# A change to a kernel

A Trainium2 kernel in raw Bass. Each change is traced through the code before it is run; then its result is given, and at the end why.

## The inputs

From the reference program:

~~~python
D_MODEL = 2048
BATCH = 1
SEQ = 256
DEPTH = 1
CHUNK = 64
N_META = 16
Q_BLOCK = 128
N_BRANCH = 2
BRANCH_WIDTH = D_MODEL // 2
HD_A = 128
H_A = BRANCH_WIDTH // HD_A
KV_A = H_A // 2
ROT_A = HD_A // 4
H_IDX = D_MODEL // 128
D_IDX = 64
ROT_IDX = D_IDX // 4
TOPK_MAX = 256
DK_B = 128
H_B = BRANCH_WIDTH // DK_B
DV_B = BRANCH_WIDTH // H_B
ROPE_THETA = 500000.0
EPS = 1e-6
SPLIT_SIZES = (H_A * HD_A, KV_A * HD_A, KV_A * HD_A, BRANCH_WIDTH,
               H_IDX * D_IDX, D_IDX, H_IDX,
               H_B * DK_B, H_B * DK_B, H_B * DV_B, BRANCH_WIDTH,
               N_BRANCH * D_MODEL)
N_IN = sum(SPLIT_SIZES)
GRID_W = 64
HEAD_DIM = 128
N_Q_HEADS = 8
N_KV_HEADS = 2
Q_PER_KV = N_Q_HEADS // N_KV_HEADS
ATTN_W = N_Q_HEADS * HEAD_DIM
KV_W = N_KV_HEADS * HEAD_DIM
ROPE_THETA_2 = 10000.0
HYENA_W = D_MODEL - ATTN_W
HYENA_GROUPS = 8
HYENA_ORDER = 2
SHORT_TAPS = 3
FILTER_EMB = 33
FILTER_HIDDEN = 64
DECAY_TARGET = 1e-2
FAST_DECAY_PCT = 0.3
def setup_inputs(seed=0):
    out = dict(first_inputs(seed))
    for name, value in second_inputs(seed + 1).items():
        if name != "x":
            out[name + "_2"] = value
    return out
def setup_inputs(seed=0):
    import zlib
    import numpy as np
    out = dict(_drawn_inputs(seed))
    spreads = {}
    factors = {'hgrn_lb_logits': 8.0,
     'norm_g': 3.246,
     'q_norm_g': 8.0,
     'k_norm_g': 8.0,
     'idx_k_norm_g': 5.973,
     'hgrn_out_norm_g': 17.35,
     'b_gate_2': 64.0,
     'hy_conv_b_2': 52.792,
     'flt_b1_2': 64.0,
     'flt_b2_2': 64.0,
     'flt_b3_2': 64.0,
     'flt_freq_2': 64.0,
     'q_norm_g_2': 37.091,
     'k_norm_g_2': 28.661,
     'mix_norm_g_2': 2.901,
     'flt_w1_2': 8.0,
     'flt_w2_2': 8.0,
     'flt_w3_2': 8.0,
     'flt_w4_2': 8.0,
     'ffn_norm_g_2': 8.0}
    for name, (base, spread) in spreads.items():
        noise = np.random.default_rng([zlib.crc32(name.encode()), seed]).standard_normal(out[name].shape)
        drawn = base * np.exp(spread * noise) if base else spread * noise
        out[name] = __import__('jax').numpy.asarray(drawn.astype(out[name].dtype))
    for name, factor in factors.items():
        out[name] = (out[name] * factor).astype(out[name].dtype)
    return out
~~~

## The kernel

This version passes the check below. Parts that the changes do not touch are left out, as marked.

~~~python
import math
from contextlib import ExitStack
import numpy as np
import concourse.bass as bass
from concourse import mybir
F32 = mybir.dt.float32
F32R = mybir.dt.float32r
I32 = mybir.dt.int32
ALU = mybir.AluOpType
ACT = mybir.ActivationFunctionType
AX_X = mybir.AxisListType.X
P = 128
D = 2048
T = 256
NT = T // P
META = 16
TM = META + T
KEYS = ((0, 72), (72, 72), (144, 128))
KT = D // P
W = 512
EPS = 1e-6
BW = D // 2
BKT = BW // P
HA, KVA, HD = 8, 4, 128
HI, DI = 16, 64
TOPK = 64
CHUNK = 64
ROT_A, ROT_I = HD // 4, DI // 4
THETA_1, THETA_2 = 500000.0, 10000.0
HB = 8
N_FIRST, N_STAGES, N_CONSTS, N_LATER = 2, 19, 7, 5
LEVELS = 7
C_QA, C_KA, C_VA, C_ZA, C_QI, C_KI = 0, 1024, 1536, 2048, 3072, 4096
C_WI, C_QB, C_FB, C_IB, C_ZB, C_GATES = 4160, 4176, 5200, 6224, 7248, 8272
HQ2, HKV2 = 8, 2
U_W = 3 * BW
PROJ2_W = U_W + BW + 2 * HKV2 * HD
FEATS, HID = 33, 64
D_FF = 5632
FKT = D_FF // P
GRID_W = 64
NEG, TAKEN, BIG = -2.0e38, -3.0e38, 1.0e30
ROUND = 12582912.0
PI_1 = 3.140625
PI_2 = float((np.array([math.pi - PI_1], np.float32).view(np.uint32) & np.uint32(0xFFFFF000)).view(np.float32)[0])
PI_3 = float(np.float32(math.pi - PI_1 - PI_2))
def hybrid_layers(nc, a, out):
    ctx = ExitStack()
    with ctx:
        base = 4224
        spot = [base]
        def at(name, shape, dt, offset):
            return nc.alloc_sbuf_tensor_at(name, shape, dt, offset=offset)
        def place(name, shape, dt=F32):
            t = at(name, shape, dt, spot[0])
            spot[0] += -(-4 * int(np.prod(shape[1:])) // 32) * 32
            return t
# ... lines 58 to 66 stand in the diff
        vec_a = place("vec_a", [P, 96])
        vec_b = place("vec_b", [P, 74])
        vec_c = place("vec_c", [P, 37])
        g_q = place("g_q", [P, HD])
        g_k = place("g_k", [P, HD])
        g_i = place("g_i", [P, DI])
        g_o = place("g_o", [P, HD])
        g_q2 = place("g_q2", [P, HD])
        g_k2 = place("g_k2", [P, HD])
        rope_a = place("rope_a", [P, NT, 2, ROT_A // 2])
        rope_am = place("rope_am", [META, 2, ROT_A // 2])
        rope_i = place("rope_i", [P, NT + 1, 2, ROT_I // 2])
        rope_2 = place("rope_2", [P, NT, 2, 2, 32])
        masks_at = spot[0]
        masks = place("masks", [P, LEVELS + 1, P], I32)
        ones = place("ones", [P, 1])
        ms = place("ms", [P, 16])
        rt = place("rt", [P, 16])
        rs = place("rs", [P, 16])
        nw = place("nw", [P, 16])
        rx = place("rx", [P, 4])
        sm = place("sm", [P, 3, 4])
        lb = place("lb", [P, 3, HB])
        feat_sum = place("feat_sum", [P, P])
        w1_hi = place("w1_hi", [P, FEATS + 1], F32R)
# ... lines 92 to 97 stand in the diff
        rope_q = place("rope_q", [P, NT, 4, ROT_A // 2])
        rope_k = place("rope_k", [P, NT, 4, ROT_A // 2])
# ... lines 100 to 110 stand in the diff
        hf_lo = at("hf_lo", [P, KT - 2, T], F32R, f_at + 18 * KB + LINE)
        assert f_at + 32 * KB + LINE <= x1_at
        hm_hi = at("hm_hi", [P, KT, T], F32R, f_at + 64)
        hm_lo = at("hm_lo", [P, KT, T], F32R, f_at + 64 + 16 * KB)
        y_hi = at("y_hi", [P, 2, BKT, T], F32R, y0 + 64)
        y_lo = at("y_lo", [P, 2, BKT, T], F32R, y0 + 16 * KB + 64)
        kw_raw = at("kw_raw", [P, KT, DI + HI], F32, y0)
        kw_hi = at("kw_hi", [P, KT, DI + HI], F32R, y0 + 5 * KB)
# ... lines 119 to 125 stand in the diff
        stage_a = at("stage_a", [96, P], F32, d0 + 40 * KB)
        stage_b = at("stage_b", [74, P], F32, d0 + 41 * KB)
        stage_c = at("stage_c", [37, P], F32, d0 + 42 * KB)
        z = at("z", [P, NT, D], F32, d0)
        sq = at("sq", [P, W], F32, x1_at + 13 * KB)
        v = at("v", [P, len(KEYS), KVA * HD], F32, d0 + 16 * KB)
        fbt = at("fbt", [P, HB, TM], F32, d0 + 21 * KB + 512)
        ib = at("ib", [P, NT, BW], F32, d0 + 30 * KB)
        ibm = at("ibm", [META, BW], F32, d0 + 38 * KB)
        FM_SLOTS = 3
        ibt = at("ibt", [P, FM_SLOTS, TM], F32, d0 + 42 * KB)
        kvt = at("kvt", [P, FM_SLOTS, TM], F32, d0 + 34 * KB)
        dg = at("dg", [P, TM], F32, d0 + 31 * KB)
        onesq = at("onesq", [P, P], F32, d0 + 33 * KB)
        qb = at("qb", [P, NT, BW], F32, d0 + 46 * KB)
        qa = at("qa", [P, NT, HA * HD], F32, d0 + 22 * KB)
        oa = at("oa", [P, NT, HA * HD], F32, d0 + 22 * KB)
        ka = at("ka", [P, NT, KVA * HD], F32, d0 + 38 * KB)
        kam = at("kam", [META, KVA * HD], F32, d0 + 54 * KB)
        qi = at("qi", [P, NT, HI * DI], F32, d0 + 46 * KB)
# ... lines 146 to 165 stand in the diff
        hq = at("hq", [P, 4, T], F32, g0 + 3 * 4352)
        ql = at("ql", [P, 4, T], F32, g0 + 3 * 4352 + 4096)
        kl = at("kl", [P, 4, T], F32, g0 + 3 * 4352 + 2 * 4096)
        attn = at("attn", [P, NT, 4, P], F32, g0 + 3 * 4352 + 3 * 4096)
        state = at("state", [P, 4, P], F32, g0 + 3 * 4352 + 4 * 4096)
        klm = at("klm", [P, 4, META], F32, g0 + 3 * 4352 + 4 * 4096 + 2048)
        kd = at("kd", [P, 4, P], F32, d0 + 16 * KB)
        kdm = at("kdm", [META, 4, P], F32, d0 + 18 * KB)
        merged = at("merged", [P, NT, D], F32, d0 + 22 * KB)
        sg = at("sg", [P, 2, NT, W], F32, d0 + 38 * KB)
        sg_early = at("sg_early", [P, 2, 2, NT, W], F32, x1_at)
        mt = at("mt", [P, NT, W], F32, d0 + 46 * KB)
        junk2 = at("junk2", [P, D], F32, h_at)
        x1t_hi0 = at("x1t_hi0", [P, 4, T], F32R, d0 - LINE)
        x1t_lo0 = at("x1t_lo0", [P, 4, T], F32R, d0 + 4 * KB - LINE + 64)
        x1t = at("x1t", [P, 3, 2, 4, T], F32R, d0 + 8 * KB)
        filt = at("filt", [P, 2, 4, W], F32, d0 + 60 * KB)
        f_arg = at("f_arg", [P, P], F32, d0)
        f_n = at("f_n", [P, P], F32, d0 + 512)
        f_m = at("f_m", [P, P], F32, d0 + 1024)
        f_r = at("f_r", [P, P], F32, d0 + 1536)
        f_h = at("f_h", [P, P], F32, d0 + 2048)
        f_w2 = at("f_w2", [P, P], F32, d0 + 2560)
        f_w3 = at("f_w3", [P, P], F32, d0 + 3072)
        f_w4 = at("f_w4", [P, 2 * BW], F32, d0 + 4 * KB)
        decay = at("decay", [P, NT, BW], F32, d0 + 12 * KB)
        taps = at("taps", [P, 2, NT, BW], F32, d0 + 20 * KB)
        absd = at("absd", [P, 2, NT, BW], F32, d0 + 36 * KB)
        t_cos = at("t_cos", [P, 2, P], F32, d0 + 76 * KB)
# ... lines 195 to 201 stand in the diff
        uq = at("uq", [P, 2, NT, W], F32, h_at + 8 * KB)
        zt = at("zt", [P, NT, BW], F32, h_at + 8 * KB)
        sq2 = at("sq2", [P, W], F32, h_at + 16 * KB)
        u = at("u", [P, 2, 2, T], F32, d0 + 32 * KB)
        dgm = at("dgm", [P, T], F32, d0 + 46 * KB)
        onesm = at("onesm", [P, P], F32, d0 + 47 * KB)
        ukv = at("ukv", [P, NT, W], F32, d0 + 40 * KB)
        kt2 = at("kt2", [P, HKV2, T], F32, d0 + 44 * KB)
        p2 = at("p2", [P, 2, 2, T], F32, d0 + 46 * KB)
        pt2 = at("pt2", [P, 2, 2, NT, P], F32, d0 + 50 * KB)
        spec = at("spec", [P, 4, W], F32, d0 + 48 * KB)
# ... lines 213 to 219 stand in the diff
        mt2 = at("mt2", [P, 4, T], F32, h_at + 16 * KB)
        hid = at("hid", [P, FKT, T], F32, d0)
        hid_junk = at("hid_junk", [P, D], F32, d0)
        st_hi = at("st_hi", [P, 2, 4, T], F32R, d0 + 44 * KB + 64)
        st_lo = at("st_lo", [P, 2, 4, T], F32R, d0 + 52 * KB + 64)
        gact = at("gact", [P, 4, T], F32, d0 + 60 * KB + LINE)
        hact = at("hact", [P, 4, T], F32, d0 + 64 * KB + LINE)
        dg2 = at("dg2", [P, T], F32, d0 + 68 * KB + LINE)
        onesq2 = at("onesq2", [P, P], F32, d0 + 70 * KB)
        zf = at("zf", [P, 3, 3, P], F32, x1_at)
        prod = at("prod", [P, 3, P], F32, x1_at + 4608)
        rest = at("rest", [P, 3, P], F32, x1_at + 6144)
        part = at("part", [P, 3, P], F32, x1_at + 7680)
        names = ["total", "shift", "lost", "lost2"]
        gp = {n: at(n, [P, P], F32, x1_at + 9216 + 512 * i) for i, n in enumerate(names)}
        ps = [ctx.enter_context(nc.psum_tensor(f"ps{i}", [P, W], F32)) for i in range(8)]
        def sem(name):
            return ctx.enter_context(nc.semaphore(name))
        consts_in = sem("consts_in")
        later_in = sem("later_in")
        stages_in = sem("stages_in")
        squared = sem("squared")
        rs_ready = sem("rs_ready")
        turn_lo = sem("turn_lo")
        turn_hi = sem("turn_hi")
        turn_done = sem("turn_done")
        kw_stage = sem("kw_stage")
        kw_in = sem("kw_in")
        first_in = sem("first_in")
        x_in = [sem(f"x_in{c}") for c in range(4)]
        meta_in = sem("meta_in")
        meta_stage = sem("meta_stage")
        raw_first = sem("raw_first")
        first_hi = sem("first_hi")
        first_lo = sem("first_lo")
        warm_ready = sem("warm_ready")
        raw_in = [sem(f"raw_in{s}") for s in range(4)]
        split_hi = sem("split_hi")
        split_lo = sem("split_lo")
        half_done = sem("half_done")
        chunk_kept = sem("chunk_kept")
        dg_ready = sem("dg_ready")
        rsb_prod = sem("rsb_prod")
# ... lines 263 to 398 left out
        CHUNKS2 = [U_W, U_W + W, U_W + BW] + [W * i for i in U_ORDER]
# ... lines 400 to 430 left out
        H_BANK = [2 + k % 6 for k in range(KT)]
        IDX_AT = QI_AT[1] + 7
        IDX_UNITS = [(0, list(range(e + 6 * u, min(e + 6 * u + 6, HI), 2))) for u in range(3) for e in range(2)] \
            + [(1, [h]) for h in range(HI)]
# ... lines 435 to 455 left out
        assert HG_AT[0] >= ZB_AT + 4 and TOP_AT[1] + 8 < ATT_AT + 2 * HA and HG_END[1] + 10 <= 8 * Q_P1
# ... lines 457 to 517 left out
        def _(sp):
# ... lines 519 to 545 left out
            sp.dma_start(kw_raw[:, :, :], tile_rows(w_in, 0, D, slice(C_KI, C_KI + DI + HI))).then_inc(kw_in, 16)
            def load_halves(q, w, c0):
                for s in range(4):
                    sp.wait_ge(split_lo, 8 * q + 2 * s - 6)
                    sp.dma_start(raw[:, s, :, :].rearrange("p k (e n) -> p (k e) n", e=2),
                                 tile_rows(w, (s % 2) * BW, BW, slice(c0 + (s // 2) * T, c0 + (s // 2) * T + T))
# ... lines 552 to 568 left out
            def load_branches2(j):
                for s in range(4):
# ... lines 571 to 573 left out
                    sp.dma_start(raw[:, s, :, :].rearrange("p k (e n) -> p (k e) n", e=2),
                                 tile_rows(w, 0, BW, slice(c0, c0 + T))).then_inc(raw_in[s], 16)
# ... lines 576 to 590 left out
            with sp.Fori(0, D_FF // W) as j:
                for i, w in enumerate((a["w_ffn_gate_2"][0], a["w_ffn_up_2"][0])):
                    for s in range(4):
                        sp.wait_ge(split_lo, 8 * (Q_FFN + i + 2 * j) + 2 * s - 6)
                        sp.dma_start(raw[:, s, :, :].rearrange("p k (e n) -> p (k e) n", e=2),
                                     tile_rows(w, (s // 2) * BW, BW, bass.ds(j * W + (s % 2) * T, T))
# ... lines 597 to 600 left out
            for s in range(4):
                q = Q_DOWN + FKT // 4 - 1
                sp.wait_ge(split_lo, 8 * q + 2 * s - 6)
                sp.dma_start(raw[:, s, :, :].rearrange("p (k e) n -> p k (e n)", e=2),
                             tile_rows(a["w_ffn_down_2"][0], D_FF - 4 * P + (s % 2) * 2 * P, 2 * P,
                                       slice((s // 2) * BW, (s // 2) * BW + BW))).then_inc(raw_in[s], 16)
# ... lines 607 to 613 left out
        def _(pool):
# ... lines 615 to 635 left out
            const_loads = [
                (rope_a[:, :, :, :], a["c_rope_a"][META:TM].rearrange("(b p) c n -> p b c n", p=P)),
                (rope_am[:, :, :], a["c_rope_a"][0:META]),
                (rope_i[:, 0:NT, :, :], a["c_rope_i"][META:TM].rearrange("(b p) c n -> p b c n", p=P)),
                (rope_i[:, NT, :, :], a["c_rope_i"][0:P]),
                (g_q[:, :], a["q_norm_g"].broadcast_to([P, HD])),
                (g_k[:, :], a["k_norm_g"].broadcast_to([P, HD])),
                (g_i[:, :], a["idx_k_norm_g"].broadcast_to([P, DI])),
# ... lines 644 to 651 left out
            assert len(later_loads) == N_LATER
            assert len(const_loads) == N_CONSTS and len(stage_loads) == N_STAGES
# ... lines 654 to 710 left out
            for table, name in ((t_cos, "c_cos"), (t_sin, "c_sin"), (i_cos, "c_icos"), (i_sin, "c_isin")):
# ... lines 712 to 715 left out
        def _(act):
# ... lines 717 to 738 left out
            def keep_h_hi(k):
                act.wait_ge(h_turned, k + 1)
                act.activation(h_hi[:, k, META:TM], ps[H_BANK[k]][:, 0:T], ACT.Copy, scale=vec_a[:, k:k + 1]
# ... lines 742 to 782 left out
            def keep_chunk(n):
# ... lines 784 to 790 left out
                elif c0 < C_KI:
                    dst = [qi[:, b, c0 - C_QI:c0 - C_QI + W] for b in range(NT)]
                elif c0 < C_FB:
                    dst = [qb[:, b, c0 - C_QB:c0 - C_QB + W] for b in range(NT)]
                elif c0 < C_GATES:
                    dst = [z[:, b, BW + c0 - C_ZB:BW + c0 - C_ZB + W] for b in range(NT)]
# ... lines 797 to 828 left out
            def squares(heads):
                act.wait_ge(rs_ready, n_roots[0])
                for i, (p, src, col) in enumerate(heads):
                    ins = act.activation(sqj[0:p, :], src, ACT.Square, accum_out=ms[0:p, col:col + 1])
# ... lines 833 to 852 left out
            def attention_step(g):
# ... lines 854 to 889 left out
                if r == 0 and 0 <= i < NT * HA:
# ... lines 891 to 894 left out
                    ins = keep_bank(pt[0:72, i % 2, 0:2, :].rearrange("p k n -> p (k n)"), bank, 72)
                    if i >= HA:
                        ins = keep_bank(pt[:, i % 2, 2, :], bank, P, c0=2 * P)
                    ins.then_inc(pt_kept, 1)
                for b in range(NT):
                    if g == ZA_AT + 2 * b:
# ... lines 901 to 904 left out
                        act.activation(silu_a[:, :], z[:, b, 0:BW], ACT.Sigmoid).then_inc(za_sig, 1)
                    if g == ZB_AT + 2 * b:
# ... lines 907 to 910 left out
                        act.activation(silu_a[:, :], z[:, b, BW:D], ACT.Sigmoid).then_inc(zb_sig, 1)
            def hgrn_step(g, half):
# ... lines 913 to 934 left out
                for c in range(NT):
                    if e == 7 + 2 * c:
                        act.wait_ge(hb_kept, 2 * half + c + 1)
                        squares([(P, qb[:, c, (4 * half + i) * HD:(4 * half + i + 1) * HD], 4 * c + i) for i in range(4)])
# ... lines 939 to 943 left out
            def branch_step(g):
                if 2 <= g < KT // 2:
                    for k in (2 * g, 2 * g + 1):
                        keep_h_hi(k)
                if g == META_AT + 2:
                    act.wait_ge(meta_stage, 2)
                    act.activation(h_hi[:, :, 0:META], mg[:, :, :], ACT.Copy).then_inc(meta_stage, 1)
                if g == KW_AT - 2:
                    act.wait_ge(kw_in, 16)
                    act.activation(kw_hi[:, :, :], kw_raw[:, :, :], ACT.Copy).then_inc(kw_stage, 1)
                if g == KW_AT + 3:
                    act.wait_ge(kw_stage, 3)
                    act.activation(kwt[:, :], ps[2][0:DI + HI, 0:TM], ACT.Copy).then_inc(kw_stage, 1)
# ... lines 957 to 969 left out
                if g == KWT_AT + 2:
                    act.wait_ge(kw_stage, 5)
                    for i in range(3):
                        p = META if i == 2 else P
                        ins = act.activation(kiw[0:p, i, :], ps[5][0:p, i * (DI + HI):(i + 1) * (DI + HI)],
# ... lines 975 to 1043 left out
            def attention2_step(g):
# ... lines 1045 to 1064 left out
                if r == 0 and 0 <= i < 8:
                    b, h = i // 4, 2 * (i % 4)
                    act.wait_ge(o_prod, base_i + i + 1)
                    act.activation(ya_hi[:, h:h + 2, b * P:(b + 1) * P],
# ... lines 1069 to 1089 left out
            def hyena_step(g):
# ... lines 1091 to 1109 left out
                if 0 <= w < 4:
                    act.wait_ge(z_turned, 4)
                    for i in (2 * w, 2 * w + 1):
                        act.activation(ut[:, 2 * BKT + i, :], ut[:, 2 * BKT + i, :], ACT.Copy,
                                       scale=vec_a[:, 64 + i:65 + i]).then_inc(z_biased, 1)
                for i in range(4):
                    if g == ZS_AT[i] + 2:
# ... lines 1117 to 1119 left out
                        act.activation(even[:, :], ps[ZS_BANK[i][0]][:, :], ACT.Copy).then_inc(z_even, 1)
# ... lines 1121 to 1189 left out
        def _(dve):
# ... lines 1191 to 1240 left out
            dve.tensor_copy(vec_a[:, 0:KT], ps[1][:, 0:KT]).then_inc(vec_kept, 1)
            dve.wait_ge(vec_kept, 1)
            def keep_h_lo(k):
                dve.wait_ge(h_hi_kept, k + 1)
                dve.scalar_tensor_tensor(h_lo[:, k, META:TM], ps[H_BANK[k]][:, 0:T], vec_a[:, k:k + 1],
                                         h_hi[:, k, META:TM].bitcast(F32), ALU.mult, ALU.subtract).then_inc(h_lo_kept, 1)
# ... lines 1247 to 1280 left out
            qi_h = qi[:, :, :].rearrange("p b (h d) -> p b h d", d=DI)
# ... lines 1282 to 1299 left out
            def norm_step(g):
                if g == KI_AT:
                    dve.wait_ge(kw_stage, 6)
                    head_norm(kiw[:, :, 0:DI], P, NT + 1, DI, g_i)
                if g == KI_AT + 1:
                    half = ROT_I // 2
                    tmp = [sq[:, i * 3 * half:(i + 1) * 3 * half].rearrange("p (g d) -> p g d", d=half)
                           for i in range(4)]
                    rotate(kiw[:, :, 0:half], kiw[:, :, half:2 * half], rope_i[:, :, 0, :], rope_i[:, :, 1, :], tmp)
                if g == KI_AT + 2:
                    for i in range(2):
                        dve.tensor_copy(ki2[:, :, i, :], kiw[:, :, 0:DI])
                    dve.tensor_scalar(wi[:, :, :], kiw[:, 0:NT, DI:DI + HI], HI ** -0.5 * DI ** -0.5, None,
                                      ALU.mult).then_inc(ki_ready, 1)
                    dve.wait_ge(ki_ready, 1)
                if g == KIT_AT + 2:
                    dve.wait_ge(ki_turned, 1)
                    dve.tensor_copy(kit[:, :], ps[2][:, 0:TM]).then_inc(ki_kept, 1)
                for i in range(2):
                    for b in range(NT):
                        if g == QI_AT[i] + b:
                            dve.wait_ge(chunk_kept, kept_by(CHUNK_OF[C_QI + i * W]))
                            rotate_heads(qi_h[:, b, 8 * i:8 * i + 8, :], P, 8, ROT_I // 2, rope_i[:, b],
                                         (qi_ready, NT * i + b + 1))
                    if g == QI_AT[i] + 5:
                        dve.wait_ge(qi_turned, i + 1)
                        for p in range(2):
                            x = 4 * i + 2 * p
                            ins = dve.tensor_copy(qit[:, x:x + 2, :].rearrange("p h t -> p (h t)"), ps[6 + p][:, :])
# ... lines 1329 to 1348 left out
            def select_step(g):
                u = g - IDX_AT - 2
                if 0 <= u < len(IDX_UNITS):
# ... lines 1352 to 1354 left out
                    for x, h in enumerate(heads):
                        src = relu[:, u % 2, x * nk:(x + 1) * nk]
                        added = unit_heads_before(u) + x
                        if added % HI == 0:
                            ins = dve.tensor_scalar(score[:, b, 0:nk], src, wi[:, b, h:h + 1], None, ALU.mult)
                        else:
                            dve.wait_ge(idx_acc, added)
                            ins = dve.scalar_tensor_tensor(score[:, b, 0:nk], src, wi[:, b, h:h + 1],
                                                           score[:, b, 0:nk], ALU.mult, ALU.add)
                        ins.then_inc(idx_acc, 1)
                for b in range(NT):
# ... lines 1366 to 1369 left out
                    if slot == 0:
                        dve.wait_ge(idx_acc, HI * (b + 1))
# ... lines 1372 to 1380 left out
            def softmax_step(g):
# ... lines 1382 to 1404 left out
                for b in range(NT):
                    if g == ZA_AT + 2 * b:
                        dve.wait_ge(za_sig, 2 * b + 1)
                        dve.tensor_tensor(z[:, b, 0:BW], z[:, b, 0:BW], silu_a[:, :], ALU.mult).then_inc(za_sig, 1)
                    if g == OA_AT + b:
                        dve.wait_ge(za_sig, 4)
                        dve.wait_ge(o_kept, NT * HA)
                        dve.tensor_tensor(z[:, b, 0:BW], z[:, b, 0:BW], oa[:, b, :], ALU.mult).then_inc(ya_ready, 1)
                    if g == ZB_AT + 2 * b:
                        dve.wait_ge(zb_sig, 2 * b + 1)
                        dve.tensor_tensor(z[:, b, BW:D], z[:, b, BW:D], silu_a[:, :], ALU.mult).then_inc(zb_sig, 1)
                    if g == ZB_AT + 2 * b + 1:
                        dve.wait_ge(zb_sig, 2 * b + 2)
                        dve.wait_ge(later_in, 16 * N_LATER)
                        zb_h = z[:, b, BW:D].rearrange("p (h d) -> p h d", d=HD)
                        link(dve.tensor_tensor(zb_h, zb_h, g_o[:, :].unsqueeze(1).broadcast_to([P, HB, HD]), ALU.mult))
            def hgrn_step(g, half):
# ... lines 1422 to 1500 left out
                for c in range(NT):
                    if e == 6 + 2 * c:
                        dve.wait_ge(hb_prod, 2 * half + c + 1)
                        dve.tensor_copy(qb[:, c, half * W:half * W + W], ps[6 + c][:, :]).then_inc(hb_kept, 1)
                if e == 9:
                    dve.wait_ge(squared, (3 + half + 1) * NT)
                    rstd(P, 8, HD)
                    for c in range(NT):
                        for i in range(4):
                            cols = slice((h0 + i) * HD, (h0 + i + 1) * HD)
                            zz = z[:, c, BW + (h0 + i) * HD:BW + (h0 + i + 1) * HD]
                            ins = dve.scalar_tensor_tensor(zz, qb[:, c, cols], rs[:, 4 * c + i:4 * c + i + 1], zz,
                                                           ALU.mult, ALU.mult)
                    ins.then_inc(y_ready, 1)
            def branch_step(g):
                if 2 <= g < KT // 2:
                    for k in (2 * g, 2 * g + 1):
                        keep_h_lo(k)
                if g == META_AT + 2:
                    dve.wait_ge(meta_stage, 1)
                    dve.tensor_tensor(mg[:, :, :], ps[2][:, 0:KT * META].rearrange("p (k t) -> p k t", t=META),
                                      vec_a[:, 0:KT].unsqueeze(2).broadcast_to([P, KT, META]),
                                      ALU.mult).then_inc(meta_stage, 1)
                if g == META_AT + 3:
                    dve.wait_ge(meta_stage, 3)
                    dve.tensor_tensor(h_lo[:, :, 0:META], mg[:, :, :], h_hi[:, :, 0:META].bitcast(F32),
                                      ALU.subtract).then_inc(meta_stage, 1)
                if g == KW_AT - 2:
                    dve.wait_ge(kw_stage, 1)
                    dve.tensor_tensor(kw_lo[:, :, :], kw_raw[:, :, :], kw_hi[:, :, :].bitcast(F32),
                                      ALU.subtract).then_inc(kw_stage, 1)
                if g == VEC_AT + 2:
                    for i, (bank, c0, dst, first, n) in enumerate(((6, 0, vec_a, KT, 96), (7, 0, vec_b, 0, 74),
# ... lines 1534 to 1650 left out
            def filter_step(g):
# ... lines 1652 to 1707 left out
                if g == SPEC_AT + 1:
                    dve.wait_ge(f_norm, 1)
                    dve.reciprocal(inv_norm[:, :], ps[2][:, 0:BKT]).then_inc(inv_kept, 1)
# ... lines 1711 to 1761 left out
            def attention2_step(g):
# ... lines 1763 to 1783 left out
                if r == 0 and 0 <= i < 8:
                    b, h = i // 4, 2 * (i % 4)
                    dve.wait_ge(ya_hi_kept, i + 1)
                    dve.tensor_tensor(ya_lo[:, h:h + 2, b * P:(b + 1) * P],
                                      ps[ATT2_BANK[i % 3]][:, 0:2 * P].rearrange("p (h t) -> p h t", t=P),
                                      ya_hi[:, h:h + 2, b * P:(b + 1) * P].bitcast(F32),
# ... lines 1790 to 1806 left out
            def hyena_step(g):
# ... lines 1808 to 1837 left out
                if g == Z_AT:
                    dve.wait_ge(u_conv, 16)
                    dve.tensor_tensor(ut[:, 2 * BKT:, :], ut[:, 2 * BKT:, :], ut[:, BKT:2 * BKT, :],
                                      ALU.mult).then_inc(z_ready, 1)
                for i in range(4):
                    if g == ZX_AT[i]:
# ... lines 1844 to 1846 left out
                        dve.tensor_tensor(zx[:, part, 0, :], even[:, :], odd, ALU.add)
                        a_, b_ = ((odd, even[:, :]), (even[:, :], odd))[1 - part]
# ... lines 1849 to 1876 left out
                for r in range(4):
                    if g == YH_AT[r] + 4:
# ... lines 1879 to 1884 left out
                        for x in range(2):
                            i = 2 * r + x
                            cols = slice(x * T, (x + 1) * T)
                            dve.scalar_tensor_tensor(tmp[:, cols].rearrange("p (n s) -> p s n", s=2),
                                                     ps[6 + r % 2][:, cols].rearrange("p (s n) -> p s n", s=2),
                                                     inv_norm[:, i:i + 1],
                                                     ut[:, 2 * BKT + i, :].rearrange("p (n s) -> p s n", s=2),
# ... lines 1892 to 2030 left out
        def _(pe):
            def product(dst, left, w_h, w_l, first, last):
                hi, lo = left
                pe.matmul(dst, hi, w_h, start=first, stop=False)
                pe.matmul(dst, hi, w_l, start=False, stop=False)
                return pe.matmul(dst, lo, w_h, start=False, stop=last)
# ... lines 2037 to 2070 left out
                                pe.wait_ge(turn_lo, 8 * e + held[-1] + 1)
                            for x in range(2):
                                for b in range(NT):
                                    c = (2 * w + x) * P
                                    ins = pe.transpose(ps[bank][:, x * T + b * P:x * T + (b + 1) * P],
                                                       src[:, b, c:c + P], ident[:, :])
                            ins.then_inc(turn_done, 1)
            def turned(e, h):
                pe.wait_ge(turn_lo, 8 * e + h + 1)
            def x1_tile(k, i):
                cols = slice(i * P, (i + 1) * P)
                return x1t_row(k, cols)
            def chunk(q, halves, left, dsts, width=W, step=None, new=None, fresh=False):
                n = 2 * len(halves)
                for x, h in enumerate(halves):
                    if new is not None:
                        turned(new, h)
                    if fresh:
                        pe.wait_ge(y_lo_kept, max(h + 1, 2))
                    first_step = isinstance(q, int) and q == 0 and h == 0
                    if isinstance(q, int) and q == 0 and h:
                        pe.wait_ge(h_lo_kept, 2 * h + 2)
                    if first_step:
                        for e in range(2):
                            pe.wait_ge(h_lo_kept, e + 1)
                            pe.wait_ge((first_lo, split_lo)[e], 1)
                            for i, dst in enumerate(dsts):
                                ins = product(dst, left(e, i), w_hi[:, 0, e, 0:width], w_lo[:, 0, e, 0:width],
                                              e == 0, False)
                    else:
                        pe.wait_ge(split_hi, 8 * q + h + 1)
                        for e in range(2):
                            k = 2 * x + e
                            for i, dst in enumerate(dsts):
                                by_high(dst, left(k, i), w_hi[:, h % 4, e, 0:width], k == 0)
                        pe.wait_ge(split_lo, 8 * q + h + 1)
                        for e in range(2):
                            k = 2 * x + e
                            for i, dst in enumerate(dsts):
                                ins = pe.matmul(dst, left(k, i)[0], w_lo[:, h % 4, e, 0:width],
                                                start=False, stop=(k == n - 1))
                    ins.then_inc(half_done, 1)
                    if step is not None:
                        step(8 * q + h)
# ... lines 2115 to 2121 stand in the diff
                    f = 2 * FM.index(q) + half
                    if h % 4 == 0:
                        if q in (CHUNK_OF[C_KA], CHUNK_OF[C_FB]):
                            pe.wait_ge(chunk_kept, kept_by(q - 2 + half))
                        if f >= 2:
                            pe.wait_ge(fm_kept, 2 * f - 2)
                    by_tile(q, h, 4 * (h % 4), h_moving, [ps[3 * half + x][:, 0:TM] for x in range(2)], KT - 1)
                    step(8 * q + h)
                    turn_step(8 * q + h)
            def turn_units(g):
                for n in FM_BACK:
                    c0 = CHUNKS[n][0]
                    for u in range(4):
                        if g == 8 * n + 3 + 4 * (u // 2) + FM_TURN + 2 * (u % 2):
                            t = fm_turn(n, u)
                            pe.wait_ge(fm_kept, fm_unit(n, u) + 1)
                            pe.wait_ge(ki_kept, 1)
                            if t:
                                pe.wait_ge(fm_back, t)
                            if c0 == C_IB and u == 0:
                                pe.wait_ge(o_kept, NT * HA)
                            src = (ibt if c0 >= C_IB else kvt)[:, t % FM_SLOTS, :]
                            if c0 == C_VA:
                                for b, (k, n_k) in enumerate(KEYS):
                                    ins = pe.transpose(ps[2][0:n_k, b * P:(b + 1) * P], src[:, k:k + n_k], ident[:, :])
                                ins.then_inc(fm_turned, 1)
                                continue
                            pe.transpose(ps[2][0:META, 0:P], src[:, 0:META], ident[:, :])
                            for b in range(NT):
                                ins = pe.transpose(ps[2][:, (b + 1) * P:(b + 2) * P],
                                                   src[:, META + b * P:META + (b + 1) * P], ident[:, :])
                            ins.then_inc(fm_turned, 1)
            def h_tile(k, i):
                cols = slice(0, META) if i == 2 else slice(META + i * P, META + (i + 1) * P)
                return h_hi[:, k, cols], h_lo[:, k, cols]
            def merged_tile(k, i):
                cols = slice(i * P, (i + 1) * P)
                return hm_hi[:, k, cols], hm_lo[:, k, cols]
            def warm(n, cols=W):
                for _ in range(n):
                    pe.matmul(ps[0][:, 0:cols], junk[:, 0:P], junk[:, 0:cols], start=True, stop=True)
            def turn_h(k):
                if k % 4 == 0:
                    pe.wait_ge(x_in[k // 4], 16 * NT)
# ... lines 2166 to 2174 left out
            pe.transpose(ps[1][:, 0:KT], stage_a[0:KT, :], ident[0:KT, 0:KT]).then_inc(vec_turned, 1)
# ... lines 2176 to 2180 left out
            def attention_step(g):
# ... lines 2182 to 2189 left out
                for x in range(2):
                    if g == QI_AT[x] + 2:
                        pe.wait_ge(qi_ready, NT * x + NT)
                        pe.wait_ge(qi_kept, 1) if x else pe.wait_ge(rsb_kept, 1)
                        for i in range(4):
                            for b in range(NT):
                                c = (i % 2) * T + b * P
                                ins = pe.transpose(ps[6 + i // 2][:, c:c + P],
                                                   qi[:, b, (4 * x + i) * P:(4 * x + i + 1) * P], ident[:, :])
                        ins.then_inc(qi_turned, 1)
                u = g - IDX_AT
                if 0 <= u < len(IDX_UNITS) and u % 2 == 0:
# ... lines 2202 to 2208 left out
                    for x in range(len(heads)):
                        for e in range(2):
                            h = IDX_UNITS[u + e][1][x]
                            rows = slice(e * DI, e * DI + DI)
                            ins = pe.matmul(ps[6 + e][:, x * nk:(x + 1) * nk], qit[rows, h // 2, b * P:(b + 1) * P],
                                            kit[rows, 0:nk], start=True, stop=True)
# ... lines 2215 to 2243 left out
                if r == 0 and 0 <= i < NT * HA:
# ... lines 2245 to 2248 left out
                    for k, (_k0, n_k) in enumerate(KEYS[0:2 + b]):
                        ins = pe.matmul(dst, pt[0:n_k, i % 2, k, :], v[0:n_k, k, cols], start=(k == 0), stop=(k == 1 + b))
# ... lines 2251 to 2270 left out
            def hgrn_step(g, half):
# ... lines 2272 to 2275 left out
                if e == 4:
# ... lines 2277 to 2281 left out
                    for i in range(2):
                        for x in range(2):
                            for b in range(NT):
                                h = h0 + 2 * i + x
                                ins = pe.transpose(ps[6 + i][:, x * T + b * P:x * T + (b + 1) * P],
                                                   qb[:, b, h * HD:(h + 1) * HD], ident[:, :])
# ... lines 2288 to 2327 left out
                    for i in range(4):
                        ins = pe.matmul(ps[7][:, i * P:(i + 1) * P], kd[:, i, :], ib[:, 0, vals[i]], start=True, stop=True)
                    ins.then_inc(st_prod, 1)
                for c in range(NT):
                    if e == 4 + 2 * c:
                        pe.wait_ge(st_kept, 2 * half + c + 1)
                        for i in range(4):
                            dst = ps[6 + c][:, i * P:(i + 1) * P]
                            pe.matmul(dst, attn[:, c, i, :], ib[:, c, vals[i]], start=True, stop=False)
                            ins = pe.matmul(dst, ql[:, i, c * P:(c + 1) * P], state[:, i, :], start=False, stop=True)
                        ins.then_inc(hb_prod, 1)
            def y_step(g):
                for i, (at_slot, bank) in enumerate(YT):
                    if g == at_slot:
                        if i < 4:
                            pe.wait_ge(ya_ready, NT)
                        else:
                            pe.wait_ge(y_ready, 2)
                        if i in (2, 3):
                            pe.wait_ge(hb_kept, 4)
                        if i in (4, 5):
                            pe.wait_ge(chunk_kept, N_PROJ)
                        if i > 5:
                            pe.wait_ge(y_lo_kept, i - 1)
                        for e in range(2):
                            k = 2 * (i % 4) + e
                            for b in range(NT):
                                c = (i // 4) * BW + k * P
                                ins = pe.transpose(ps[bank][:, e * T + b * P:e * T + (b + 1) * P], z[:, b, c:c + P],
                                                   ident[:, :])
                        ins.then_inc(y_turned, 1)
            def branch_step(g):
                y_step(g)
                if g < KT // 2 - 2:
                    for k in (2 * g + 4, 2 * g + 5):
                        turn_h(k)
                if g == META_AT:
                    pe.wait_ge(meta_in, 16)
                    pe.wait_ge(h_lo_kept, KT - 3)
                    for k in range(KT):
                        ins = pe.transpose(ps[2][:, k * META:(k + 1) * META], xm[:, k * P:(k + 1) * P],
                                           ident[0:META, 0:META])
                    ins.then_inc(meta_stage, 1)
                if g == KW_AT:
# ... lines 2372 to 2379 stand in the diff
                    pe.wait_ge(vec_kept, 4)
                    n = DI + HI
                    for i in range(3):
                        cols = slice(0, META) if i == 2 else slice(META + i * P, META + (i + 1) * P)
                        ins = pe.transpose(ps[5][0:META if i == 2 else P, i * n:(i + 1) * n], kwt[:, cols],
                                           ident[0:n, 0:n])
                    ins.then_inc(kw_stage, 1)
                if g == VEC_AT:
                    pe.wait_ge(stages_in, 16 * N_STAGES)
                    for bank, c0, src, n in ((6, 0, stage_a, 96), (7, 0, stage_b, 74), (7, P, stage_c, 37), (7, 2 * P, stage_g, 32)):
                        pe.transpose(ps[bank][:, c0:c0 + n], src[0:n, :], ident[0:n, 0:n]).then_inc(vec_turned, 1)
                if g == RSB_AT:
                    pe.wait_ge(dg_ready, 1)
                    pe.wait_ge(vec_kept, 4)
                    pe.matmul(ps[7][:, 0:TM], onesq[:, :], dg[:, :], start=True, stop=True).then_inc(rsb_prod, 1)
                attention_step(g)
                turn_units(g)
                for half in range(2):
                    hgrn_step(g, half)
            for n, (c0, width, m) in enumerate(CHUNKS):
                if m:
                    chunk_fm(n, branch_step)
                    continue
                if n - 2 in FM:
                    pe.wait_ge(fm_kept, fm_unit(max(x for x in FM if x < n), 1 + 2 * (n % 2)) + 1)
                elif n >= 2:
                    pe.wait_ge(chunk_kept, kept_by(n - 2))
                bank = 3 * (n % 2)
                chunk(n, range(8), h_tile, [ps[bank + b][:, 0:width] for b in range(NT)], width, branch_step)
            def filter_step(g):
                for i, w in ((1, f_w2), (2, f_w3)):
                    if g == SIN_AT[i - 1] + 1:
                        pe.wait_ge(fw_in, 16 * 4)
                        pe.wait_ge(f_h_ready, i)
                        pe.matmul(ps[3 * i - 3][:, 0:P], w[:, :], f_h[:, :], start=True, stop=True).then_inc(f_prod, 1)
                for c in range(2):
                    if g == TAPS_AT[c]:
                        pe.wait_ge(f_h_ready, 3)
                        pe.wait_ge(late_in, 16 * 4)
                        pe.wait_ge(br_kept, 4)
                        if c:
                            pe.wait_ge(f_banks, 1)
                        for part in range(2):
# ... lines 2423 to 2427 left out
                if g == SPEC_AT - 1:
# ... lines 2429 to 2431 left out
                    for i in range(BKT):
# ... lines 2433 to 2436 left out
                if r == 0 and 0 <= i < 4:
# ... lines 2438 to 2442 left out
                    for b in range(NT):
                        left = (t_cos, t_sin)[part][:, b, :]
# ... lines 2445 to 2524 left out
            def hyena_step(g):
# ... lines 2526 to 2529 left out
                if 0 <= w < 4:
# ... lines 2531 to 2534 left out
                    for x in range(4):
                        i = 4 * (w % 2) + x
                        src = ut[:, 2 * BKT + i, :].rearrange("p (n s) -> p s n", s=2)[:, b, :]
                        ins = pe.transpose(ps[ZT_BANK[w]][:, x * P:(x + 1) * P], src, ident[:, :])
                    ins.then_inc(z_turned, 1)
                for i in range(4):
                    if g == ZS_AT[i]:
# ... lines 2542 to 2545 left out
                        for b in range(NT):
                            ins = pe.matmul(ps[ZS_BANK[i][b]][:, :], (t_cos, t_sin)[part][:, b, :],
# ... lines 2548 to 2573 left out
            def ya_moving(k):
                return ya_hi[:, k, :], ya_lo[:, k, :]
            def gate2(q):
                c = GATE_QUAD.index(q)
                for h in range(8):
# ... lines 2579 to 2584 left out
                    chunk_wide(q, h, 4 * (h % 4), x1_moving, (3 * (1 - half), 3 * (1 - half) + 1), KT - 1, branch2_step)
            def branches2(q):
                j = P_QUAD.index(q)
                pe.wait_ge(yh_lo_kept, 4)
                for h in range(8):
# ... lines 2590 to 2592 left out
                    chunk_wide(q, h, 4 * (h % 2), (yh_moving, ya_moving)[i], ((2, 5), (6, 7))[half], BKT - 1)
            def chunk_u(n, step):
                q, m = Q_PROJ2 + n, n - 3
                for h in range(8):
# ... lines 2597 to 2602 left out
                    by_tile(q, h, 4 * (h % 4), x1_moving, [ps[3 * (1 - half) + x][:, 0:T] for x in range(2)], KT - 1)
# ... lines 2604 to 2626 left out
            def chunk_ff(q, banks, new=None, step=None):
                for h in range(8):
                    if new is not None:
                        turned(new, 2 * (2 * (h // 4) + h % 2) + 1)
                    by_tile(q, h, 8 * (h // 4) + 4 * (h % 2), ht_moving,
                            [ps[banks[2 * (h // 2 % 2) + x]][:, 0:T] for x in range(2)], KT - 1)
# ... lines 2633 to 2664 left out
            def down_last(k, par):
                pe.wait_ge(hs_lo, k + 1)
                for h in range(8):
                    s = 2 * (h // 2 % 2) + h % 2
                    outs = [(4 * b + 2 * (h // 4) + e, e, slice(b * P, (b + 1) * P)) for e in range(2) for b in range(NT)]
                    if h == 7:
                        pe.wait_ge(split_lo, 8 * (Q_DOWN + k) + h + 1)
                        for bank, e, cols in outs:
                            product(ps[bank][:, :], (st_hi[:, par, s, cols], st_lo[:, par, s, cols]),
# ... lines 2674 to 2690 left out
def constants():
# ... lines 2692 to 2697 left out
    c = {"c_ident": np.eye(P, dtype=f), "c_rope_a": rope(ROT_A), "c_rope_i": rope(ROT_I)}
# ... lines 2699 to 2712 left out
    at = np.arange(T, dtype=f)
# ... lines 2714 to 2726 left out
    deltas = np.abs(np.linspace(math.log(1e-2) / 1.5, math.log(1e-2) / 0.3, BW, dtype=f))
# ... lines 2728 to 2753 left out
~~~

## The check

Each version is built for the chip and then run in the instruction-level simulator with its race detector on. The run must end, and the outputs must be finite and agree with the reference within bounds. A version can fail by a data race, a semaphore race, a deadlock, NaN or inf, wrong values, a read of memory that it has not written, or a refusal by the build. The simulator fills memory that was never written with NaN and refuses most reads of bytes that still belong to an earlier tile.

## Change 1, to the kernel above

~~~diff
--- before.py
+++ after.py
@@ -58,9 +58,12 @@
         raw = place("raw", [P, 4, 4, W])
         w_hi = place("w_hi", [P, 4, 2, W], F32R)
         w_lo = place("w_lo", [P, 4, 2, W], F32R)
+        LINE, PHASE, HROW = 256, 64, 320
+        spot[0] += (PHASE - spot[0]) % LINE
         h_at = spot[0]
-        h_hi = place("h_hi", [P, KT, TM], F32R)
-        h_lo = place("h_lo", [P, KT, TM], F32R)
+        h_hi = at("h_hi", [P, KT, HROW], F32R, h_at)
+        h_lo = at("h_lo", [P, KT, HROW], F32R, h_at + 4 * KT * HROW)
+        spot[0] += 4 * (2 * KT * HROW - HROW + TM)
         x1_at = spot[0]
         x1 = place("x1", [P, NT, D])
         ident = place("ident", [P, P])
@@ -92,6 +95,7 @@
         w1_lo = place("w1_lo", [P, FEATS])
         inv_norm = place("inv_norm", [P, BKT])
         top8 = place("top8", [P, 8])
+        stage_g_at = spot[0]
         stage_g = place("stage_g", [P, P])
         vec_g = place("vec_g", [P, 32])
         rsb = place("rsb", [P, TM])
@@ -100,11 +104,10 @@
         rope_km = place("rope_km", [META, 4, ROT_A // 2])
         rsq = place("rsq", [P, 2, NT, 4])
         gcol = place("gcol", [P, 1])
-        LINE, PHASE = 256, 64
         d0 = spot[0] + (PHASE - spot[0]) % LINE + LINE
         KB = 1024
-        y0 = d0 + 56 * KB
-        assert y0 + 34 * KB <= nc.sbuf_usable_end, (y0 + 34 * KB, nc.sbuf_usable_end)
+        y0 = d0 + 53 * KB
+        assert y0 + 32 * KB + 64 <= nc.sbuf_usable_end, (y0 + 32 * KB, nc.sbuf_usable_end)
         f_at = h_at + (PHASE - h_at) % LINE
         hf_hi = at("hf_hi", [P, KT, T], F32R, f_at)
         hf_lo01 = at("hf_lo01", [P, 2, T], F32R, f_at + 16 * KB + 64)
@@ -119,7 +122,7 @@
         kw_lo = at("kw_lo", [P, KT, DI + HI], F32R, y0 + 10 * KB)
         mg = at("mg", [P, KT, META], F32, y0 + 20 * KB)
         kwt = at("kwt", [DI + HI, TM], F32, y0 + 15 * KB)
-        sqj = at("sqj", [P, P], F32, y0 + 31 * KB + 512)
+        sqj = at("sqj", [P, P], F32, stage_g_at)
         xt = at("xt", [P, NT, D], F32, d0)
         xm = at("xm", [META, D], F32, d0 + 16 * KB)
         junk = at("junk", [P, D], F32, d0 + 32 * KB)
@@ -146,20 +149,20 @@
         k0 = d0 + 43 * KB
         kiw = at("kiw", [P, NT + 1, DI + HI], F32, k0)
         ki2 = at("ki2", [P, NT + 1, 2, DI], F32, k0 + 960)
-        a0 = y0
+        a0 = d0 + 56 * KB
         qt = at("qt", [P, HA, T], F32, a0)
         kt = at("kt", [P, KVA, TM], F32, a0 + 8 * KB)
-        qit = at("qit", [P, HI // 2, T], F32, a0 + 14 * KB)
-        kit = at("kit", [P, TM], F32, a0 + 22 * KB)
-        wi = at("wi", [P, NT, HI], F32, a0 + 24 * KB + 512)
-        s0 = a0 + 24 * KB + 640
+        qit = at("qit", [P, HI // 2, T], F32, a0 + 12 * KB + 512)
+        kit = at("kit", [P, TM], F32, a0 + 20 * KB + 512)
+        wi = at("wi", [P, NT, HI], F32, a0 + 21 * KB + 768)
+        s0 = a0 + 22 * KB
         score = at("score", [P, NT, TM], F32, s0)
         relu = at("relu", [P, 2, 2 * TM], F32, s0 + 2176)
         logit = at("logit", [P, 2, TM], F32, s0 + 2176)
-        silu_a = at("silu_a", [P, BW], F32, a0 + 18 * KB)
+        silu_a = at("silu_a", [P, BW], F32, a0 + 16 * KB + 512)
         prob = at("prob", [P, 2, TM], F32, s0 + 2 * 2176)
-        pt = at("pt", [P, 2, 3, P], F32, a0 + 14 * KB)
-        g0 = a0
+        pt = at("pt", [P, 2, 3, P], F32, a0 + 12 * KB + 512)
+        g0 = d0 + 54 * KB
         forget = at("forget", [P, 4, TM], F32, g0)
         back = at("back", [P, 4, TM], F32, g0 + 4352)
         hkey = at("hkey", [P, 4, TM], F32, g0 + 2 * 4352)
@@ -195,7 +198,7 @@
         t_sin = at("t_sin", [P, 2, P], F32, d0 + 78 * KB)
         i_cos = at("i_cos", [P, 2, P], F32, d0 + 56 * KB)
         i_sin = at("i_sin", [P, 2, P], F32, d0 + 58 * KB)
-        even = at("even", [P, W], F32, d0 + 88 * KB)
+        even = at("even", [P, W], F32, h_at + 36 * KB)
         zx = at("zx", [P, 2, 2, W], F32, d0 + 40 * KB)
         ut = at("ut", [P, 3 * BKT, T], F32, h_at)
         qt2 = at("qt2", [P, HQ2, T], F32, h_at)
@@ -213,7 +216,7 @@
         sg2 = at("sg2", [P, 2, 2, NT, W], F32, d0 + 32 * KB)
         ft = at("ft", [P, 2, W], F32, masks_at)
         rope_q2 = at("rope_q2", [P, NT, 2, 4, 32], F32, masks_at)
-        ya_hi = at("ya_hi", [P, BKT, T], F32R, d0 + 80 * KB)
+        ya_hi = at("ya_hi", [P, BKT, T], F32R, d0 + 76 * KB)
         ya_lo = at("ya_lo", [P, BKT, T], F32R, f_at + 24 * KB)
         yh = at("yh", [P, 2, 2, BKT // 2, T], F32R, d0 + 60 * KB)
         merged2 = at("merged2", [P, KT, T], F32, h_at)
@@ -2115,7 +2118,7 @@
                     if isinstance(q, int):
                         turn_step(8 * q + h)
             def h_moving(k):
-                return h_hi[:, k, :], h_lo[:, k, :]
+                return h_hi[:, k, 0:TM], h_lo[:, k, 0:TM]
             def chunk_fm(q, step):
                 for h in range(8):
                     half = h // 4
@@ -2372,8 +2375,8 @@
                     pe.wait_ge(kw_stage, 2)
                     pe.wait_ge(meta_stage, 4)
                     for k in range(KT):
-                        ins = product(ps[2][0:DI + HI, 0:TM], (kw_hi[:, k, :], kw_lo[:, k, :]), h_hi[:, k, :],
-                                      h_lo[:, k, :], k == 0, k == KT - 1)
+                        ins = product(ps[2][0:DI + HI, 0:TM], (kw_hi[:, k, :], kw_lo[:, k, :]), h_hi[:, k, 0:TM],
+                                      h_lo[:, k, 0:TM], k == 0, k == KT - 1)
                     ins.then_inc(kw_stage, 1)
                 if g == KWT_AT:
                     pe.wait_ge(kw_stage, 4)
~~~

### Trace

1. Hunks in order.
- Lines 58-66: `LINE`, `PHASE`, `HROW = 320` move up; h_at is aligned; h_hi/h_lo get 320-column rows; x1_at is placed by a formula.
- Lines 92-97: the name `stage_g_at`.
- Lines 100-110: y0 goes from d0+56 KB to d0+53 KB, and the assert asks for 32 KB + 64 rather than 34 KB.
- Line 122: sqj moves onto stage_g.
- Lines 149-165: a0 is d0+56 KB; kt's neighbours are packed tighter; g0 is d0+54 KB.
- `even` moves from d0+88 KB to h_at+36 KB.
- ya_hi moves from d0+80 KB to d0+76 KB.
- h_moving and the kw product slice `0:TM`.

2. Padded rows. One row is 1280 bytes, so h_hi takes 20480 and h_lo ends at h_at+40960. The spot advance is 4*(10240-48) = 40768, so the last row's padding (192 bytes) lies in x1. Do any accesses touch columns 272-319? The printed accesses use `META:TM`, `0:META`, h_tile's slices and now `0:TM`. The whole-row readers were exactly the two that gained `0:TM`. Operands keep K=128 and N=272, within one bank. This closes on those slices.

3. Space, in bytes. 4224 + raw 32768 + w_hi 16384 + w_lo 16384 = 69760; aligned, h_at = 69952. x1_at = 110720. x1 and ident bring 127616; the vectors and gains 131296; rope tables 132896; masks 136992; the small ones up to lb 137472; feat_sum, w1_hi, w1_lo, inv_norm and top8 138368; stage_g to gcol 141472. d0 = 141472+160+256 = 141888. y0 = 196160, and y0+32 KB+64 = 228992. The old layout's asserted end was 135744+92160 = 227904, and it passed. The SBUF page of the Trainium skill gives 224 KiB active, 229376; `nc.sbuf_usable_end` itself is not printed. The new end is 384 bytes under the physical one, so a refusal is possible but not shown.

4. The a0 group, relative to a0. qt 0-8192; kt 4352 bytes to 12544; qit starts at 12800 and ends at 20992, where kit starts; kit ends at 22080; wi at 22272-22400; s0 = 22528; score to 24704; relu to 29056. pt 12800-15872 and silu_a 16896-20992 lie over qit only, as they did before. The end relative to d0 is 86400, under the asserted 87104. No new overlap inside the group.

5. g0 group. state is at 13056+16384 and klm ends at 31744, so the group ends at d0+85 KB = 87040, inside. Its new first 2 KB, d0+54..56 KB, lie over kam, and qb ends exactly at 54 KB. kam's last reader is left out.

6. sqj on stage_g. Can squares write before stage_g is transposed? PE transposes stage_g at VEC_AT, and KWT_AT waits `vec_kept, 4` before raising kw_stage; the key norm's input is copied by ACT after `kw_stage, 5`. Any squares call that ACT makes after that copy comes after the transposes on PE; whether an earlier squares call exists is left out.

7. `even` at h_at+36..38 KB. ut takes 0-24 KB, ya_lo 24-32 KB, x1 starts at 39.8 KB. Layer 1's h_lo occupies those bytes and hm_lo ends at 32 KB+64, so nothing printed is live there in the hyena steps. It closes on the offsets.

8. y_hi now starts at d0+53 KB+64; qb is `d0 + 46 * KB` with 8 KB, so it ends at 54 KB. The last KB of qb is c=1, columns 768-1023: heads 6 and 7. DVE reads these at e == 9 of half 1: `dve.scalar_tensor_tensor(zz, qb[:, c, cols], ...)`, then y_ready. The y_hi row for k=0 is filled from transposes i=0, whose PE wait is only `pe.wait_ge(ya_ready, NT)`; only i ≥ 4 waits y_ready. Does the ACT copy of i=0 come after the DVE read? YT's slots and ACT's y code are left out. A possible race, open. In the other direction, absd ends at d0+52 KB and mt at 50 KB, so the lower y0 does not meet these.

9. ya_hi at d0+76 KB is 8 rows of 1 KB, up to 84 KB. t_cos stays at d0+76..77 KB and t_sin at d0+78..79 KB. So ya_hi rows 0 and 2 are exactly t_cos and t_sin. At the old 80 KB both tables were clear. Are the tables dead when attention2 writes?

10. Writers: `act.activation(ya_hi[:, h:h + 2, b * P:(b + 1) * P]`. Unit i=0 (b=0, h=0) writes row 0, columns 0-127: the bytes of t_cos[:, 0, :]. Unit 1 (h=2) writes t_sin[:, 0, :]. Units 4 and 5 (b=1) write the second halves. Middle unit 3 (h=6) touches rows 6, 7 only; last unit 7 the same rows.

11. Readers: filter_step (`left = (t_cos, t_sin)[part][:, b, :]`), and again hyena_step at ZS_AT: `pe.matmul(ps[ZS_BANK[i][b]][:, :], (t_cos, t_sin)[part][:, b, :]`. Which comes first, attention2 or ZS? CHUNKS2 begins with U_W, U_W+W, U_W+BW: q and kv, then the u chunks. uq at h_at+8 KB shares bytes with ut rows 8-15, so q is turned before those rows are written, and Z_AT reads them after `u_conv, 16`. zx (d0+40..48 KB) covers kt2 (44-46 KB) and p2, so the second part of zx must follow all attention2 scores.

12. zx has no dimension for the two channel halves, and `even` is one buffer, so the four ZS rounds go half by half: the later rounds read t_cos and t_sin after zx of the first. With ATT2_BANK rotating over three banks, units 0 to 4 must have left PSUM by the time unit 7's output is accumulated. So units 0, 1 and 4 have overwritten the tables before at least the later ZS rounds, and probably before all four.

13. Is there a reload? The printed load is one loop over t_cos, t_sin, i_cos and i_sin, which must come before the filter's spectrum; its remaining lines are left out. No second load is printed. ZS would multiply zt by attention output in place of cosines. The values are finite and written. The ACT write leads to PE through the bank-freeing waits, so an ordered stale use is likelier than a race report.

14. Weighing. The ya_hi overlap with the tables follows from printed offsets and buffer reuse, on every schedule. The qb/y_hi overlap is met earlier but is only possible, and the space margin is thin but plausible. The forecast is finite but wrong hyena spectra, hence an output out of bounds; a race at qb is the second candidate.

Verdict before the run: it gives wrong values (chance of passing: 24 in 100).

### Result

The version read memory that it had not written, or went out of bounds.

~~~text
RuntimeError: Attempt to read data for sbuf tensor qb_120 (id: 77) accessed memory that's potentially conflicting with
  - y_hi_96 (line 53, 
~~~

## Trying a fix

Step 8 found it: the message, cut after "line 53,", names a read of qb_120 against y_hi_96. The repair separates their bytes, since a PE wait could deadlock on left-out slots. Step 9's ya_hi overlap with t_cos and t_sin needs the same separation.

~~~diff
--- before.py
+++ after.py
@@ -60,4 +60,6 @@
         w_lo = place("w_lo", [P, 4, 2, W], F32R)
         LINE, PHASE, HROW = 256, 64, 320
+        ms = place("ms", [P, 16])
+        rt = place("rt", [P, 16])
         spot[0] += (PHASE - spot[0]) % LINE
         h_at = spot[0]
@@ -84,6 +86,4 @@
         masks = place("masks", [P, LEVELS + 1, P], I32)
         ones = place("ones", [P, 1])
-        ms = place("ms", [P, 16])
-        rt = place("rt", [P, 16])
         rs = place("rs", [P, 16])
         nw = place("nw", [P, 16])
@@ -107,5 +107,5 @@
         d0 = spot[0] + (PHASE - spot[0]) % LINE + LINE
         KB = 1024
-        y0 = d0 + 53 * KB
+        y0 = d0 + 53 * KB + 128
         assert y0 + 32 * KB + 64 <= nc.sbuf_usable_end, (y0 + 32 * KB, nc.sbuf_usable_end)
         f_at = h_at + (PHASE - h_at) % LINE
@@ -141,5 +141,5 @@
         dg = at("dg", [P, TM], F32, d0 + 31 * KB)
         onesq = at("onesq", [P, P], F32, d0 + 33 * KB)
-        qb = at("qb", [P, NT, BW], F32, d0 + 46 * KB)
+        qb = at("qb", [P, NT, BW], F32, d0 + 45 * KB + 192)
         qa = at("qa", [P, NT, HA * HD], F32, d0 + 22 * KB)
         oa = at("oa", [P, NT, HA * HD], F32, d0 + 22 * KB)
@@ -147,5 +147,5 @@
         kam = at("kam", [META, KVA * HD], F32, d0 + 54 * KB)
         qi = at("qi", [P, NT, HI * DI], F32, d0 + 46 * KB)
-        k0 = d0 + 43 * KB
+        k0 = d0 + 42 * KB + 768
         kiw = at("kiw", [P, NT + 1, DI + HI], F32, k0)
         ki2 = at("ki2", [P, NT + 1, 2, DI], F32, k0 + 960)
@@ -196,5 +196,5 @@
         absd = at("absd", [P, 2, NT, BW], F32, d0 + 36 * KB)
         t_cos = at("t_cos", [P, 2, P], F32, d0 + 76 * KB)
-        t_sin = at("t_sin", [P, 2, P], F32, d0 + 78 * KB)
+        t_sin = at("t_sin", [P, 2, P], F32, d0 + 57 * KB)
         i_cos = at("i_cos", [P, 2, P], F32, d0 + 56 * KB)
         i_sin = at("i_sin", [P, 2, P], F32, d0 + 58 * KB)
@@ -217,5 +217,5 @@
         ft = at("ft", [P, 2, W], F32, masks_at)
         rope_q2 = at("rope_q2", [P, NT, 2, 4, 32], F32, masks_at)
-        ya_hi = at("ya_hi", [P, BKT, T], F32R, d0 + 76 * KB)
+        ya_hi = at("ya_hi", [P, BKT, T], F32R, d0 + 77 * KB)
         ya_lo = at("ya_lo", [P, BKT, T], F32R, f_at + 24 * KB)
         yh = at("yh", [P, 2, 2, BKT // 2, T], F32R, d0 + 60 * KB)
~~~

qb starts where ibt and the shifted ki2 end, and ends at d0+54464, exactly where y_hi begins. Moving ms and rt into the alignment gap lowers d0 to 141632, so y_lo ends at 228864, below the end already accepted. ya_hi then spans d0+77 to 85 KB, clear of t_cos and the moved t_sin. Left-out waits around sg, the table loads and kw_raw remain the risk, as does a hidden fault later in the kernel. Chance of passing: 66 in 100.

The patched version passed the check.

The run confirms the separation: `qb` now ends where `y_hi` starts, with no wait added. It was not run on a chip. The patch cures the fault and keeps the change's layout aim, but `qb` now shares its first 832 bytes with `sg`, whose timing is left out. The moved `t_sin` now lies over bytes of `y_hi`, and the lines that order its load are left out too; for both overlaps only the passed run speaks. The deadlock named as the reason against a PE wait is a guess at left-out slots. No run tested the move of `ya_hi` and `t_sin` alone.

## Why change 1 failed

The rule that decides the case comes from the check: most reads of bytes last taken by another tensor are refused. Before the change `y0` was d0+56 KB, and that distance from the end of `qb` was the only printed thing that kept row 0 of `y_hi` from overwriting `qb`.

A chip would likely be harmed: `y_hi` data would replace live `qb` values (not run).

The trace in hindsight. Step 8 reached the overlap and then left it "A possible race, open"; step 14 ranked it "only possible". The printed waits said more: in `y_step`, units 2 and 3 wait `hb_kept, 4` and only `i >= 4` waits `y_ready`, while units 0 and 1 have neither wait (the slots in `YT` are left out). Nothing printed holds the row-0 write behind the last reads of `qb`. Step 8 also weighed only the DVE reader, though `squares(` and the PE transposes of `qb` read there too, and step 14 expected a race report, although the check refuses most reads of another tensor's bytes.

Steps 9 to 13 found a real overlap of `ya_hi` with `t_cos` and `t_sin`; its effect was not run, as the earlier fault stopped the simulation. Steps 13 and 14 forecast finite wrong values from it, but the same check would likely refuse a read of `t_cos` or `t_sin` bytes that `ya_hi` had taken. Step 14's "on every schedule" also rests on an order of rounds whose slots, `ZS_AT` and `ZX_AT`, are not printed. The patched version does not have this overlap. The totals of step 3 recount correctly.

To carry over. When a base offset such as `y0` is lowered, compare every buffer built on it with the end of each neighbour below. An overlap in bytes that both buffers use is safe only where the new writer is ordered after the old buffer's last access to those bytes. Where the lines that would show this order are left out, the overlap stays a real candidate for the failure.
